# A change to a kernel

A Trainium2 kernel in raw Bass. Each change is traced through the code before it is run; then its result is given, and at the end why.

## The inputs

From the reference program:

~~~python
D_MODEL = 1024
BATCH = 1
SEQ = 256
DEPTH = 1
HEAD_DIM = 64
N_Q_HEADS = D_MODEL // HEAD_DIM
N_KV_HEADS = N_Q_HEADS // 8
WINDOW = 128
ROPE_THETA = 10000.0
ATTN_WIDTH = N_Q_HEADS * HEAD_DIM
KV_WIDTH = N_KV_HEADS * HEAD_DIM
POOL_WINDOWS = (2, 4, 8, 16)
POOL_WIDTH = D_MODEL // 2
POOL_GROUP = POOL_WIDTH // len(POOL_WINDOWS)
N_BRANCHES = 2
IN_WIDTH = ATTN_WIDTH + 2 * KV_WIDTH + POOL_WIDTH + N_BRANCHES * D_MODEL
IN_SPLITS = (ATTN_WIDTH, ATTN_WIDTH + KV_WIDTH, ATTN_WIDTH + 2 * KV_WIDTH,
             ATTN_WIDTH + 2 * KV_WIDTH + POOL_WIDTH)
N_EXPERTS = 32
TOP_K = 4
D_FF = D_MODEL
SWIGLU_LIMIT = 7.0
SWIGLU_ALPHA = 1.702
MOE_BLOCK = 256
RMS_EPS = 1e-5
MAX_POS_OFFSET = 1024
kernel_name = 'hybrid_swa_sink_pool_moe_block'
_drawn_inputs = setup_inputs
def setup_inputs(seed: int = 0) -> dict:
    key = jax.random.key(seed)
    ks = jax.random.split(key, 24)
    f32 = jnp.float32
    L = DEPTH
    def nrm(k, shape, scale):
        return jax.random.normal(k, shape, f32) * scale
    x = nrm(ks[0], (BATCH, SEQ, D_MODEL), 1.0)
    offsets = jax.random.randint(ks[1], (BATCH, 1), 0, MAX_POS_OFFSET, dtype=jnp.int32)
    positions = offsets + jnp.arange(SEQ, dtype=jnp.int32)[None, :]
    return {
        'x': x,
        'positions': positions,
        'norm_mix_g': 1.0 + nrm(ks[2], (L, D_MODEL), 0.02),
        'w_in': nrm(ks[3], (L, D_MODEL, IN_WIDTH), D_MODEL ** -0.5),
        'b_in': nrm(ks[4], (L, IN_WIDTH), 0.02),
        'attn_sinks': nrm(ks[5], (L, N_Q_HEADS), 0.5),
        'w_o_attn': nrm(ks[6], (L, ATTN_WIDTH, D_MODEL), ATTN_WIDTH ** -0.5),
        'b_o_attn': nrm(ks[7], (L, D_MODEL), 0.02),
        'w_pool_mix': nrm(ks[8], (L, len(POOL_WINDOWS), POOL_GROUP, POOL_GROUP), POOL_GROUP ** -0.5),
        'pool_scale': 1.0 + nrm(ks[9], (L, POOL_WIDTH), 0.02),
        'w_pool_up': nrm(ks[10], (L, POOL_WIDTH, D_MODEL), POOL_WIDTH ** -0.5),
        'w_out': nrm(ks[11], (L, D_MODEL, D_MODEL), D_MODEL ** -0.5),
        'norm_ffn_g': 1.0 + nrm(ks[12], (L, D_MODEL), 0.02),
        'w_router': nrm(ks[13], (L, D_MODEL, N_EXPERTS), D_MODEL ** -0.5),
        'b_router': nrm(ks[14], (L, N_EXPERTS), 0.01),
        'w_gate': nrm(ks[15], (L, N_EXPERTS, D_MODEL, D_FF), D_MODEL ** -0.5),
        'b_gate': nrm(ks[16], (L, N_EXPERTS, D_FF), 0.02),
        'w_up': nrm(ks[17], (L, N_EXPERTS, D_MODEL, D_FF), D_MODEL ** -0.5),
        'b_up': nrm(ks[18], (L, N_EXPERTS, D_FF), 0.02),
        'w_down': nrm(ks[19], (L, N_EXPERTS, D_FF, D_MODEL), D_FF ** -0.5),
        'b_down': nrm(ks[20], (L, N_EXPERTS, D_MODEL), 0.02),
        'norm_final_g': 1.0 + nrm(ks[21], (D_MODEL,), 0.02),
    }
def setup_inputs(seed=0):
    import zlib
    import numpy as np
    out = dict(_drawn_inputs(seed))
    spreads = {}
    factors = {'attn_sinks': 3.992, 'b_gate': 6.766, 'b_up': 8.0, 'b_down': 6.384, 'norm_final_g': 2.747}
    for name, (base, spread) in spreads.items():
        noise = np.random.default_rng([zlib.crc32(name.encode()), seed]).standard_normal(out[name].shape)
        drawn = base * np.exp(spread * noise) if base else spread * noise
        out[name] = jnp.asarray(drawn.astype(out[name].dtype))
    for name, factor in factors.items():
        out[name] = (out[name] * factor).astype(out[name].dtype)
    return out
~~~

## The kernel

This version passes the check below. Parts that the changes do not touch are left out, as marked.

~~~python
from contextlib import ExitStack
import concourse.bass as bass
from concourse import mybir
D = 1024
S = 256
P = 128
NT = S // P
KT = D // P
HALF = 512
NH = D // HALF
DH = 64
NQ = D // DH
NKV = NQ // 8
NPAIR = NQ // 2
ROT = DH // 2
KVW = NKV * DH
# ... lines 17 to 23 left out
NE = 32
TOPK = 4
CAP = 64
# ... lines 27 to 31 left out
RING = 12
BONUS = 7
CH_KT = 2
BPARTS = 3
CONST_COLS = {}
_at = 0
for _name, _width in (("ident", P), ("upper", P), ("slot_no", CAP), ("bias_sel", NE), ("entry_no", OVER),
                      ("upper32", NE), ("expert_no", 2), ("inv_freq", ROT), ("mask", 2 * P),
                      ("band", NG * 3 * P)):
    CONST_COLS[_name] = (_at, _at + _width)
    _at += _width
CONST_W = _at
def hybrid_block(nc, x, positions, norm_mix_g, w_in, b_in, attn_sinks, w_o_attn, b_o_attn, w_pool_mix,
# ... lines 45 to 50 stand in the diff
    ACT = mybir.ActivationFunctionType
    AX = mybir.AxisListType
    ctx = ExitStack()
    with ctx:
        def sb(name, shape, dt=f32):
            return ctx.enter_context(nc.sbuf_tensor(name, shape, dt))
        def sem(name):
            return ctx.enter_context(nc.semaphore(name))
        ring = sb("ring", [P, RING * CH_KT * D])
# ... lines 60 to 64 left out
        hT = sb("hT", [P, KT, S])
        h = sb("h", [P, NT, D])
        zq = sb("zq", [P, NT, D])
        zg = sb("zg", [P, 2, NT, D])
# ... lines 69 to 92 left out
        def cst(name, rows=P):
# ... lines 94 to 105 left out
        bias3 = kT[:, :, :, :].rearrange("p a b s -> p (a b s)").bitcast(bf16)[0:BPARTS * NE, :]
        b_dn = kpad[0:NE, :, :, :].rearrange("p a b s -> p (a b s)")
        stage = soft[0:BPARTS * NE, 0:2 * D].rearrange("p (b n) -> p b n", b=2)
        attnT = zq[:, :, :].rearrange("p t (k s) -> p (t k) s", s=S)
        pooledT = h[:, 0, :].rearrange("p (g s) -> p g s", s=S)
        mixedT = h[:, 1, :].rearrange("p (g s) -> p g s", s=S)
        pool_g = qT[:, :, :].rearrange("p (t k) s -> p t (k s)", t=NT)
# ... lines 113 to 142 left out
        bank = [ctx.enter_context(nc.psum_tensor(f"bank{n}", [P, HALF], f32)) for n in range(8)]
        G, U, Y, M = bank[0:2], bank[2:4], bank[4:6], bank[6:8]
        cols = {"kv": (D, D + 2 * KVW), "q0": (0, HALF), "q1": (HALF, D),
                "u": (D + 2 * KVW, D + 2 * KVW + POOLW)}
        g0 = IN_W - 2 * D
        for n in range(4):
            cols[f"g{n}"] = (g0 + n * HALF, g0 + (n + 1) * HALF)
# ... lines 150 to 156 stand in the diff
        def in_chunk(m):
            a, b = cols[order[m]]
            return place(m)[:, 0:KT * (b - a)].rearrange("p (k n) -> p k n", k=KT)
# ... lines 160 to 165 stand in the diff
            return n, ring[:, n * CH_KT * D:(n + 1) * CH_KT * D].rearrange("p (k n) -> p k n", k=CH_KT)
        mask_at = CONST_COLS["mask"][0]
        bonus_places = [m.rearrange("p (k n) -> p k n", k=CH_KT) for m in (
            zq[:, :, :].rearrange("p t d -> p (t d)"), zg[:, 1, :, :].rearrange("p t d -> p (t d)"),
            soft[:, 0:CH_KT * D], const_wmix[:, mask_at:mask_at + CH_KT * D], bias_zkv[:, :],
            zu_qT[:, 0:CH_KT * D], hT[:, :, :].rearrange("p k s -> p (k s)"))]
        B_ZQ, B_ZG, B_SOFT, B_CONST, B_ZKV, B_ZU, B_HT = range(BONUS)
        x_loaded = [sem(f"x_loaded{t}") for t in range(NT)]
        ident_loaded, small_loaded, wsmall_loaded = sem("ident_loaded"), sem("small_loaded"), sem("wsmall_loaded")
        g_mix_loaded, g_ffn_loaded, g_final_loaded = sem("g_mix_loaded"), sem("g_ffn_loaded"), sem("g_final_loaded")
        mix_loaded = [sem(f"mix_loaded{n}") for n in range(PLACES)]
        chunk_loaded = [sem(f"chunk_loaded{n}") for n in range(RING)]
        bonus_loaded = [sem(f"bonus_loaded{n}") for n in range(BONUS)]
        chunks_used = sem("chunks_used")
        bo_loaded, stage_loaded, bdn_loaded = sem("bo_loaded"), sem("stage_loaded"), sem("bdn_loaded")
        ones_ready, kpad_zeroed = sem("ones_ready"), sem("kpad_zeroed")
        bias3_ready = sem("bias3_ready")
# ... lines 183 to 188 stand in the diff
        kt_done, kt_copied, qt_done, qt_copied = sem("kt_done"), sem("kt_copied"), sem("qt_done"), sem("qt_copied")
        pooled_done, pooled_copied, mixed_done, mixed_copied = (
            sem("pooled_done"), sem("pooled_copied"), sem("mixed_done"), sem("mixed_copied"))
        score_done, masked, max_ready, exp_done, probs_ready = (
            sem("score_done"), sem("masked"), sem("max_ready"), sem("exp_done"), sem("probs_ready"))
# ... lines 194 to 201 stand in the diff
        top_ready, rexp_done, sel_ready, rank_done = (
            sem("top_ready"), sem("rexp_done"), sem("sel_ready"), sem("rank_done"))
        tabs_ready, cols_done, cols_ready, pos_done, oh_ready, over_done, over_ready = (
            sem("tabs_ready"), sem("cols_done"), sem("cols_ready"), sem("pos_done"), sem("oh_ready"),
            sem("over_done"), sem("over_ready"))
        pick_ready, pickw_ready, bsel_ready = sem("pick_ready"), sem("pickw_ready"), sem("bsel_ready")
        gathered, xgt_copied = sem("gathered"), sem("xgt_copied")
        gm_ready, sig_ready, um_ready, prod_ready, a_ready = (
            sem("gm_ready"), sem("sig_ready"), sem("um_ready"), sem("prod_ready"), sem("a_ready"))
        at_done, at_copied, back_done, back_copied = (
            sem("at_done"), sem("at_copied"), sem("back_done"), sem("back_copied"))
        y_copied, comb_done, comb_banks_free = (
            sem("y_copied"), sem("comb_done"), sem("comb_banks_free"))
        fin_sq, fin_root, fin_ms, fin_ready, stored = (
            sem("fin_sq"), sem("fin_root"), sem("fin_ms"), sem("fin_ready"), sem("stored"))
        def mixer_chunk_used(m):
            if m < NIN:
                return z_done, NT * (m + 1)
            if m == POOL_UP:
                return yp_done, NT * NH
            if m < WOUT:
                return ya_done, NT * (m - WO + 1)
            return out_proj_done, NT * (m - WOUT + 1)
        block = ctx.enter_context(nc.Block())
        UNITS = [(n, hp) for n in range(NT) for hp in range(NPAIR)]
        NU = len(UNITS)
        @block.sync
        def _(sp):
            for t in range(NT):
                sp.dma_start(resid[:, t, :], x[0, t * P:(t + 1) * P, :]).then_inc(x_loaded[t], 16)
                if t == 0:
                    sp.dma_start(gvec[:, :], norm_mix_g.to_broadcast([P, D])).then_inc(g_mix_loaded, 16)
            sp.dma_start(const[:, 0:P], consts[:, 0:P]).then_inc(ident_loaded, 16)
            def load_mixer(m):
                if m >= PLACES:
                    sp.wait_ge(*mixer_chunk_used(m - PLACES))
                if m < NIN:
                    a, b = cols[order[m]]
                    if m >= 3:
                        sp.wait_ge(z_ready, NT * (m - 2))
                    sp.dma_start(bias_in[:, m % 3, 0:b - a],
                                 b_in[:, a:b].to_broadcast([P, b - a])).then_inc(mix_loaded[m % PLACES], 16)
                    sp.dma_start(in_chunk(m), w_in[0, :, a:b].rearrange("(k p) n -> p k n", p=P)) \
                        .then_inc(mix_loaded[m % PLACES], 16)
                elif m == POOL_UP:
                    sp.dma_start(pool_up_sb, w_pool_up[0].rearrange("(k p) n -> p k n", p=P)) \
                        .then_inc(mix_loaded[m % PLACES], 16)
                else:
                    src, hh = (w_o_attn, m - WO) if m < WOUT else (w_out, m - WOUT)
                    sp.dma_start(half_chunk(m), src[0, :, hh * HALF:(hh + 1) * HALF]
                                 .rearrange("(k p) n -> p k n", p=P)).then_inc(mix_loaded[m % PLACES], 16)
            load_mixer(0)
            with nc.allow_non_contiguous_dma(reason="a few hundred words"):
                sp.dma_start(pos_i[:, :], positions[0].rearrange("(t p) -> p t", p=P)).then_inc(small_loaded, 16)
                sp.dma_start(pscale, pool_scale[0].rearrange("(g p) -> p g", p=P)).then_inc(small_loaded, 16)
            load_mixer(1)
            sp.dma_start(const[:, P:], consts[:, P:]).then_inc(small_loaded, 16)
            sp.dma_start(sinks, attn_sinks.to_broadcast([P, NQ])).then_inc(small_loaded, 16)
            sp.dma_start(b_rt, b_router.to_broadcast([P, NE])).then_inc(small_loaded, 16)
            load_mixer(2)
            sp.dma_start(wmix[:, :, :], w_pool_mix[0].rearrange("g c d -> c g d")).then_inc(wsmall_loaded, 16)
            sp.dma_start(w_rt[:, :, :], w_router[0].rearrange("(k p) e -> p k e", p=P)).then_inc(wsmall_loaded, 16)
# ... lines 264 to 266 left out
            def load_chunk(j, expert_a, expert_b, early=False, bonus=None):
                which, piece_no, side = j // 8, j % 8 // 2, j % 2
                e = (expert_a, expert_b)[side]
                n, dst = chunk_place(j, early)
                signal = chunk_loaded[n]
                if bonus is not None:
                    dst, signal = bonus_places[bonus], bonus_loaded[bonus]
                rows = slice(piece_no * CH_KT * P, (piece_no + 1) * CH_KT * P)
                sp.dma_start(dst, matrices[which][0, bass.ds(e, 1), rows, :]
                             .rearrange("o (k p) n -> p (o k) n", p=P)).then_inc(signal, 16)
            def chunk_free(count):
                sp.wait_ge(chunks_used, count)
                sp.nop(nofuse=True)
# ... lines 280 to 305 stand in the diff
                chunk_free(j - RING - BONUS + 1)
                load_chunk(j, 0, 1)
            for j in range(BONUS):
                chunk_free(CHUNKS + j - RING - BONUS + 1)
                load_chunk(j, 2, 3)
            with sp.Fori(1, PAIRS - 1) as i:
# ... lines 312 to 320 left out
            sp.wait_ge(over_ready, 1)
# ... lines 322 to 330 left out
            for t in range(NT):
                sp.wait_ge(fin_ready, t + 1)
                sp.dma_start(out[0, t * P:(t + 1) * P, :], h[:, t, :]).then_inc(stored, 16)
            sp.wait_ge(stored, 16 * NT)
        @block.tensor
        def _(pe):
            mm = nc.tensor.matmul
            ident = cst("ident")
            def transposes(dst, srcs, identity=ident):
# ... lines 340 to 349 stand in the diff
                for q in range(2):
                    transposes(bank[4 + 2 * t + q], [h[:, t, (4 * q + n) * P:(4 * q + n + 1) * P] for n in range(4)]) \
                        .then_inc(ht_done, 1)
            def project(m, t, kts=range(KT)):
                a, b = cols[order[m]]
                for k in kts:
# ... lines 356 to 373 stand in the diff
            project_all(3)
            pe.wait_ge(z_ready, NT * 4)
            pe.wait_ge(small_loaded, 16 * 5)
            band = cst("band").rearrange("p (g n) -> p g n", g=NG)
            for g in range(NG):
                dst = bank[6 + g // 2][:, (g % 2) * S:(g % 2 + 1) * S]
                mm(dst[:, 0:P], zu[:, 0, g * P:(g + 1) * P], band[:, g, 0:P], start=True, stop=True)
# ... lines 381 to 389 left out
            pe.wait_ge(qrot_ready, 1)
            pe.wait_ge(kt_copied, 2)
            for q in range(4):
                if q < 2:
                    dst = bank[4 + q]
                else:
                    pe.wait_ge(mixed_copied, NG if q == 2 else NG)
                    dst = bank[4 + q]
# ... lines 398 to 417 left out
            def outputs(s):
# ... lines 419 to 421 left out
                if s >= 1:
                    pe.wait_ge(o_copied, s)
                for k in range(n + 1):
                    for par in range(2):
                        last = mm(bank[7][DH * par:DH * (par + 1), (s % 4) * P:(s % 4 + 1) * P],
# ... lines 427 to 429 left out
                last.then_inc(pv_done, 1)
            for s in range(NU + 3):
# ... lines 432 to 435 left out
                for m, t, k in todo[s * per_step:(s + 1) * per_step]:
# ... lines 437 to 439 left out
                    last = project(m, t, [k])
                    if k == KT - 1:
                        last.then_inc(z_done, 1)
                if s >= 3:
                    outputs(s - 3)
            mix_arrived(POOL_UP)
            pe.wait_ge(z_ready, NT * NIN)
            for t in range(NT):
                for hh in range(NH):
                    for g in range(NG):
# ... lines 450 to 476 stand in the diff
                    transposes(bank[2 * t + q], [h[:, t, (4 * q + n) * P:(4 * q + n + 1) * P] for n in range(4)]) \
                        .then_inc(h2t_done, 1)
            for t in range(NT):
                pe.wait_ge(h2t_copied, 2 * t + 2)
                for k in range(KT):
                    last = mm(bank[4 + t][0:NE, 0:P], w_rt[:, k, :], hT[:, k, t * P:(t + 1) * P],
                              start=(k == 0), stop=(k == KT - 1))
                last.then_inc(logits_done, 1)
# ... lines 485 to 492 left out
            for t in range(NT):
                last = mm(bank[4][0:NE, 0:CAP], sel_bf[:, t, :], ones_bf[:, 0:CAP], start=(t == 0), stop=(t == NT - 1))
            last.then_inc(rank_done, 1)
            def gather(first=False):
                for k in range(KT):
                    for t in range(NT):
                        last = mm(M[k // 4][:, (k % 4) * P:(k % 4 + 1) * P], h[:, t, k * P:(k + 1) * P],
                                  pick[:, t, :, :], start=(t == 0), stop=(t == NT - 1))
                    if k % 4 == 3:
                        last.then_inc(gathered, 1)
            def overflow_places():
# ... lines 504 to 506 left out
                mm(bank[5][0:1, 32:33], ones_f[:, 0:1], over_n, start=True, stop=True).then_inc(pos_done, 1)
# ... lines 508 to 520 left out
            for q in range(2):
                for t in range(NT):
                    last = nc.tensor.transpose(bank[4][0:NE, (2 * q + t) * P:(2 * q + t + 1) * P],
                                               (rank_tab, comb_tab)[q][:, t, 0:NE], ident)
            last.then_inc(cols_done, 1)
            pe.wait_ge(bias3_ready, 2)
            def expert_pair(i, first=False):
                def weights(j):
# ... lines 529 to 531 left out
                    n, src = chunk_place(j, early=first and j < RING)
# ... lines 533 to 535 left out
                def layer(which, dst, lhs, after=None):
                    for c in range(4):
# ... lines 538 to 540 left out
                        for k in range(CH_KT):
                            kt = c * CH_KT + k
                            for hh in range(NH):
                                for side, w in ((0, wa), (1, wb)):
                                    last = mm(dst[hh][side * CAP:(side + 1) * CAP, :],
# ... lines 546 to 568 left out
                for hh in range(NH):
# ... lines 570 to 572 left out
                    if hh == 0:
                        pe.wait_ge(pickw_ready, i + 1)
                        for t in range(NT):
                            last = nc.tensor.transpose(
                                U[0][:, t * P:(t + 1) * P],
                                pickw[:, t, :, :].rearrange("p x s -> p (x s)"), ident)
                        last.then_inc(back_done, 1)
# ... lines 580 to 586 left out
                for t in range(NT):
                    for hh in range(NH):
                        sl = slice(hh * HALF, (hh + 1) * HALF)
                        if t == 0:
                            pe.wait_ge(y_copied, i * 2 + hh + 1)
                        last = mm((M, U)[t][hh][:, :], back[:, t * P:(t + 1) * P], y_sb[:, sl],
                                  start=True, stop=not first)
                        if first:
                            last = mm((M, U)[t][hh][:, :], rank_cols[:, 1, t * P:(t + 1) * P], b_dn[:, sl],
                                      start=False, stop=True)
                        last.then_inc(comb_done, 1)
# ... lines 598 to 606 left out
        def _(act):
            def copy(dst, src):
                return nc.scalar.activation(dst, src, ACT.Copy)
            nc.scalar.preload_act_table(ACT.Sqrt)
            for t in range(NT):
                act.wait_ge(x_loaded[t], 16)
                nc.scalar.activation(h[:, t, :], resid[:, t, :], ACT.Square, accum_out=ssq[:, t:t + 1]) \
# ... lines 614 to 631 stand in the diff
                     bank[6 + q][:, :].rearrange("p (g s) -> p g s", g=2)).then_inc(pooled_copied, 1)
            for g in range(NG):
                act.wait_ge(mixed_done, g // 2 * 2 + 2)
                nc.scalar.activation(mixedT[:, g, :], bank[6 + g // 2][:, (g % 2) * S:(g % 2 + 1) * S],
# ... lines 636 to 641 left out
            def exps(s):
# ... lines 643 to 645 left out
                for par in range(2):
                    sl = probs[:, s % 3, par * keys:(par + 1) * keys]
# ... lines 648 to 650 left out
            def pt_copy(s):
# ... lines 652 to 655 left out
                copy(pT[:, s % 2, 0:2 * P * (n + 1)], bank[6][:, 0:2 * P * (n + 1)]).then_inc(pt_copied, 1)
            def o_copy(s):
                n, hp = UNITS[s]
                act.wait_ge(pv_done, s + 1)
                copy(attnT[:, hp, n * P:(n + 1) * P], bank[7][:, (s % 4) * P:(s % 4 + 1) * P]).then_inc(o_copied, 1)
            for s in range(NU + 3):
                if s < NU:
                    exps(s)
                if 2 <= s < NU + 2:
# ... lines 665 to 679 stand in the diff
                    .then_inc(sq_done, 1)
                act.wait_ge(ms_ready, NT + t + 1)
                nc.scalar.activation(rms[:, t:t + 1], ms[:, t:t + 1], ACT.Sqrt).then_inc(root_done, 1)
            for q in range(4):
                act.wait_ge(h2t_done, q + 1)
                copy(hT[:, 4 * (q % 2):4 * (q % 2) + 4, (q // 2) * P:(q // 2 + 1) * P],
                     bank[q][:, :].rearrange("p (k s) -> p k s", k=4)).then_inc(h2t_copied, 1)
            for t in range(NT):
                act.wait_ge(logits_done, t + 1)
                copy(lgT[:, t, :], bank[4 + t][0:NE, 0:P]).then_inc(logits_copied, 1)
# ... lines 690 to 699 left out
            def expert_pair(i):
# ... lines 701 to 705 left out
                for hh in range(NH):
# ... lines 707 to 709 left out
                    if hh == 0:
                        act.wait_ge(back_done, i + 1)
                        copy(back[:, :], U[0][:, 0:S]).then_inc(back_copied, 1)
                act.wait_ge(chunks_used, i * CHUNKS + CHUNKS)
                for hh in range(NH):
                    copy(y_sb[:, hh * HALF:(hh + 1) * HALF], Y[hh][:, :]).then_inc(y_copied, 1)
# ... lines 716 to 732 left out
        def _(dve):
            v = nc.vector
            seq = [0]
            def link(ins):
                seq[0] += 1
                ins.then_inc(dve_seq, 1)
                dve.wait_ge(dve_seq, seq[0])
            def norm(t, n, ready):
                dve.wait_ge(sq_done, n)
                v.tensor_scalar(ms[:, t:t + 1], ssq[:, t:t + 1], 1.0 / D, EPS, ALU.mult, ALU.add) \
                    .then_inc(ms_ready, 1)
                dve.wait_ge(root_done, n)
# ... lines 745 to 753 stand in the diff
                link(v.tensor_scalar(ang[:, t, :], cst("inv_freq"), posf[:, t:t + 1], None, ALU.mult))
            MAGIC = 12582912.0
            link(v.tensor_scalar(rk, ang, 0.15915494309189535, MAGIC, ALU.mult, ALU.add))
            link(v.tensor_scalar(rk, rk, MAGIC, None, ALU.subtract))
            for part in (6.28125, 0.0019350051879882812, 3.0199159819305583e-07):
                link(v.scalar_tensor_tensor(ang, rk, -part, ang, ALU.mult, ALU.add))
# ... lines 760 to 762 left out
            v.tensor_scalar(rk, rk, 1.5707963267948966, None, ALU.add).then_inc(ang_ready, 1)
# ... lines 764 to 767 left out
            def take_z(m, t):
                dve.wait_ge(z_done, NT * m + t + 1)
                a, b = cols[order[m]]
                v.tensor_tensor(z_dst[order[m]](t), bank[2 * (m % 2) + t][:, 0:b - a], bias_in[:, m % 3, 0:b - a],
                                ALU.add).then_inc(z_ready, 1)
            def rope(src, heads, dst, t):
                def wide(table):
                    return table[:, t, None, :].to_broadcast([P, 2 * heads, ROT])
                s4 = src.rearrange("p (a r) -> p a r", r=ROT)
                sn = tmp[:, 0:heads * DH]
                link(v.tensor_tensor(sn.rearrange("p (a r) -> p a r", r=ROT), s4, wide(sin_t), ALU.mult))
                link(v.tensor_tensor(s4, s4, wide(cos_t), ALU.mult))
                s_ = src.rearrange("p (a c r) -> p a c r", c=2, r=ROT)
                n_ = sn.rearrange("p (a c r) -> p a c r", c=2, r=ROT)
                link(v.tensor_tensor(dst[:, :, 0, :], s_[:, :, 0, :], n_[:, :, 1, :], ALU.subtract))
# ... lines 783 to 788 stand in the diff
            for t in range(NT):
                k4 = kpad[:, t, :, :].rearrange("p (g r) (c d) -> p g r c d", g=NKV, c=2)
# ... lines 791 to 807 stand in the diff
                n, hp = UNITS[s]
                keys = P * (n + 1)
                pr = probs[:, s % 3, 0:2 * keys].rearrange("p (a k) -> p a k", a=2)
                dve.wait_ge(score_done, s + 1)
                mask = cst("mask")[:, 2 * P - keys:2 * P]
                for par in range(2):
                    ins = v.scalar_tensor_tensor(pr[:, par, :],
                                                 bank[4 + s % 2][:, par * keys:(par + 1) * keys],
                                                 DH ** -0.5, mask, ALU.mult, ALU.add)
                ins.then_inc(masked, 1)
# ... lines 818 to 822 left out
                v.tensor_tensor(esink, snk, mx, ALU.subtract).then_inc(max_ready, 1)
            def soft_b(s):
# ... lines 825 to 829 left out
                for par in range(2):
                    sl = probs[:, s % 3, par * keys:(par + 1) * keys]
                    ins = v.tensor_scalar(sl, sl, rden[:, par:par + 1], None, ALU.mult)
                ins.then_inc(probs_ready, 1)
            done_per_step = -(-((NIN - 5) * NT * KT) // NU)
            taken = 5 * NT
            for s in range(NU):
# ... lines 837 to 839 left out
                soft_b(s)
                while taken < NT * NIN and (taken - 5 * NT + 1) * KT <= s * done_per_step:
                    take_z(taken // NT, taken % NT)
                    taken += 1
# ... lines 844 to 849 stand in the diff
                for hh in range(NH):
                    sl = slice(hh * HALF, (hh + 1) * HALF)
                    dve.wait_ge(yp_done, 2 * t + hh + 1)
                    v.tensor_tensor(pool_g[:, t, sl], bank[2 * t + hh][:, :], zg[:, 1, t, sl], ALU.mult) \
                        .then_inc(dve_seq, 1)
                    seq[0] += 1
            dve.wait_ge(dve_seq, seq[0])
            for t in range(NT):
# ... lines 858 to 893 stand in the diff
                dve.wait_ge(lt_done, t + 1)
                link(v.tensor_tensor(lg[:, t, :], bank[6 + t][:, 0:NE], b_rt, ALU.add))
                link(v.max(v8[:, t, :], lg[:, t, :]))
                v.tensor_scalar(neg_top[:, t:t + 1], v8[:, t, 0:1], -1.0, None, ALU.mult).then_inc(top_ready, 1)
# ... lines 898 to 923 left out
            for lv in range(LEVELS):
                ins = v.tensor_scalar(over_in[:, lv:lv + 1], bank[4][0:NE, 0:1], float(CAP * (lv + 1)), None,
                                      ALU.is_gt)
            ins.then_inc(tabs_ready, 1)
# ... lines 928 to 967 left out
            def expert_pair(i, first=False):
# ... lines 969 to 982 left out
                for hh in range(NH):
                    sl = slice(hh * HALF, (hh + 1) * HALF)
# ... lines 985 to 994 left out
                for n in range(4):
                    t, hh = n // 2, n % 2
                    sl = slice(hh * HALF, (hh + 1) * HALF)
# ... lines 998 to 1019 left out
        def _(pool):
# ... lines 1021 to 1043 left out
def shape_constants():
    import numpy as np
    def at(name):
# ... lines 1047 to 1056 left out
        for blk, (src, t0) in enumerate(((0, 0), (0, P), (P, P))):
# ... lines 1058 to 1089 left out
~~~

## The check

Each version is built for the chip and then run in the instruction-level simulator with its race detector on. The run must end, and the outputs must be finite and agree with the reference within bounds. A version can fail by a data race, a semaphore race, a deadlock, NaN or inf, wrong values, a read of memory that it has not written, or a refusal by the build. The simulator fills memory that was never written with NaN and refuses most reads of bytes that still belong to an earlier tile.

## Change 1, to the kernel above

~~~diff
--- before.py
+++ after.py
@@ -45,6 +45,7 @@
                  pool_scale, w_pool_up, w_out, norm_ffn_g, w_router, b_router, w_gate, b_gate, w_up,
                  b_up, w_down, b_down, norm_final_g, consts, out):
     f32 = mybir.dt.float32
+    f32r = mybir.dt.float32r
     bf16 = mybir.dt.bfloat16
     i32 = mybir.dt.int32
     ALU = mybir.AluOpType
@@ -150,7 +151,7 @@
         order = ["kv", "q0", "q1", "u", "g0", "g1", "g2", "g3"]
         NIN = len(order)
         POOL_UP, WO, WOUT, MIXN = NIN, NIN + 1, NIN + 3, NIN + 5
-        PLACES = RING * CH_KT * D // (KT * HALF)
+        PLACES = 4
         PW = KT * HALF
         def place(m):
             return ring[:, (m % PLACES) * PW:(m % PLACES + 1) * PW]
@@ -160,6 +161,35 @@
         def half_chunk(m):
             return place(m).rearrange("p (k n) -> p k n", k=KT)
         pool_up_sb = place(POOL_UP).rearrange("p (k n) -> p k n", k=NG)
+        def f32r_at(name, words, base, shift=0):
+            addr = nc.lookup_mls(base).memorylocations[0].addr + 4 * shift
+            return nc.alloc_sbuf_tensor_at(name, [P, words], f32r, offset=addr).ap()
+        def by_tokens(ap):
+            return ap.rearrange("p (k s) -> p k s", s=S)
+        GRAN = 1024
+        SLOTS = 4
+        w_low_all = f32r_at("w_low", PLACES * PW, ring)
+        x_high = by_tokens(f32r_at("x_high", KT * S, ring, PLACES * PW))
+        x_low = by_tokens(f32r_at("x_low", KT * S, ring, PLACES * PW + KT * S))
+        w_high_all = f32r_at("w_high", SLOTS * GRAN, ring, PLACES * PW + 2 * KT * S)
+        m_high = by_tokens(f32r_at("m_high", KT * S, hT))
+        m_low = by_tokens(f32r_at("m_low", KT * S, zq))
+        PIECES = []
+        first_piece = {}
+        for m in list(range(5)) + list(range(WO, MIXN)):
+            first_piece[m] = len(PIECES)
+            width = cols[order[m]][1] - cols[order[m]][0] if m < NIN else HALF
+            PIECES += [(m, c) for c in range(KT * width // GRAN)]
+        NP_IN = first_piece[WO]
+        def piece_views(n):
+            m, c = PIECES[n]
+            width = cols[order[m]][1] - cols[order[m]][0] if m < NIN else HALF
+            nk = GRAN // width
+            at = (m % PLACES) * PW + c * GRAN
+            return (range(c * nk, (c + 1) * nk), ring[:, at:at + GRAN],
+                    w_high_all[:, n % SLOTS * GRAN:(n % SLOTS + 1) * GRAN], w_low_all[:, at:at + GRAN])
+        def mixer_loaded(m):
+            return mix_loaded[m % PLACES], sum(32 if n < NIN else 16 for n in range(m % PLACES, m + 1, PLACES))
         FIRST = 2
         def chunk_place(j, early=False):
             n = (j + FIRST - (0 if early else BONUS)) % RING
@@ -183,6 +213,9 @@
         dve_seq, act_seq = sem("dve_seq"), sem("act_seq")
         sq_done, root_done, ms_ready, h_ready = sem("sq_done"), sem("root_done"), sem("ms_ready"), sem("h_ready")
         ht_done, ht_copied = sem("ht_done"), sem("ht_copied")
+        w_high_ready, w_low_ready, w_high_used = sem("w_high_ready"), sem("w_low_ready"), sem("w_high_used")
+        ht_high_ready, ht_low_ready = sem("ht_high_ready"), sem("ht_low_ready")
+        at_high_ready, at_low_ready = sem("at_high_ready"), sem("at_low_ready")
         z_done, z_ready = sem("z_done"), sem("z_ready")
         ang_ready, sin_ready = sem("ang_ready"), sem("sin_ready")
         krot_ready, qrot_ready = sem("krot_ready"), sem("qrot_ready")
@@ -194,8 +227,8 @@
         pt_done, pt_copied, pv_done, o_copied = sem("pt_done"), sem("pt_copied"), sem("pv_done"), sem("o_copied")
         gates_ready, yp_done, ya_done, merged_ready = (
             sem("gates_ready"), sem("yp_done"), sem("ya_done"), sem("merged_ready"))
-        mt_done, mt_copied, out_proj_done, x1_ready = (
-            sem("mt_done"), sem("mt_copied"), sem("out_proj_done"), sem("x1_ready"))
+        mt_done, mt_high_ready, mt_low_ready, out_proj_done, x1_ready = (
+            sem("mt_done"), sem("mt_high_ready"), sem("mt_low_ready"), sem("out_proj_done"), sem("x1_ready"))
         h2_ready, h2t_done, h2t_copied, logits_done, logits_copied, lt_done = (
             sem("h2_ready"), sem("h2t_done"), sem("h2t_copied"), sem("logits_done"),
             sem("logits_copied"), sem("lt_done"))
@@ -280,26 +313,27 @@
             def load_first(*js):
                 for j in js:
                     n = chunk_place(j, early=True)[0] // 2
-                    last = max(m for m in range(MIXN) if m % PLACES == n)
-                    sp.wait_ge(*mixer_chunk_used(last))
+                    if n == PLACES:
+                        sp.wait_ge(ya_done, NT * NH)
+                    elif n > PLACES:
+                        sp.wait_ge(out_proj_done, NT * NH)
+                    else:
+                        sp.wait_ge(*mixer_chunk_used(max(m for m in range(MIXN) if m % PLACES == n)))
                     load_chunk(j, 0, 1, early=True)
             def load_bonus(b):
                 load_chunk(RING + b, 0, 1, bonus=b)
-            load_first(0, 1)
             sp.wait_ge(pv_done, NU)
             sp.wait_ge(z_ready, NT * NIN)
             load_bonus(B_ZKV)
             load_bonus(B_CONST)
-            load_first(2, 3, 4, 5)
-            sp.wait_ge(bias3_ready, 2)
-            load_bonus(B_SOFT)
-            load_first(6, 7)
-            sp.wait_ge(ya_done, NT * NH)
-            load_bonus(B_ZQ)
+            load_first(0, 1, 2, 3, 6, 7)
             sp.wait_ge(merged_ready, NT * NH)
             load_bonus(B_ZG)
             load_bonus(B_ZU)
-            load_first(8, 9, 10, 11)
+            sp.wait_ge(bias3_ready, 2)
+            load_bonus(B_SOFT)
+            load_first(4, 5, 8, 9, 10, 11)
+            load_bonus(B_ZQ)
             sp.wait_ge(logits_done, NT)
             load_bonus(B_HT)
             for j in range(RING + BONUS, CHUNKS):
@@ -340,10 +374,8 @@
                 for n, src in enumerate(srcs):
                     last = nc.tensor.transpose(dst[:, n * P:(n + 1) * P], src, identity)
                 return last
-            mix_seen = [0] * PLACES
             def mix_arrived(m):
-                mix_seen[m % PLACES] += 32 if m < NIN else 16
-                pe.wait_ge(mix_loaded[m % PLACES], mix_seen[m % PLACES])
+                pe.wait_ge(*mixer_loaded(m))
             pe.wait_ge(ident_loaded, 16)
             for t in range(NT):
                 pe.wait_ge(h_ready, t + 1)
@@ -356,18 +388,32 @@
                     last = mm(bank[2 * (m % 2) + t][:, 0:b - a], hT[:, k, t * P:(t + 1) * P], in_chunk(m)[:, k, :],
                               start=(k == 0), stop=(k == KT - 1))
                 return last
+            def split_piece(n, dst, x_hi, x_lo, ts=range(NT), done=None):
+                kts, _, high, low = piece_views(n)
+                high = high.rearrange("p (k n) -> p k n", k=len(kts))
+                low = low.rearrange("p (k n) -> p k n", k=len(kts))
+                pe.wait_ge(w_low_ready, n + 1)
+                for t in ts:
+                    x = slice(t * P, (t + 1) * P)
+                    for kk, k in enumerate(kts):
+                        mm(dst(t), x_lo[:, k, x], high[:, kk, :], start=(k == 0), stop=False)
+                        ins = mm(dst(t), x_hi[:, k, x], high[:, kk, :], start=False, stop=False)
+                        if t == NT - 1 and k == kts[-1]:
+                            ins.then_inc(w_high_used, 1)
+                        ins = mm(dst(t), x_hi[:, k, x], low[:, kk, :], start=False, stop=(k == KT - 1))
+                        if k == KT - 1:
+                            ins.then_inc(done, 1)
             def project_all(m):
-                mix_arrived(m)
                 if m >= 2:
                     pe.wait_ge(z_ready, NT * (m - 1))
-                for t in range(NT):
-                    if m == 0:
-                        pe.wait_ge(ht_copied, 2 * t + 2)
-                    last = project(m, t)
-                    last.then_inc(z_done, 1)
+                a, b = cols[order[m]]
+                for n in range(first_piece[m], first_piece[m + 1] if m < 4 else NP_IN):
+                    split_piece(n, lambda t: bank[2 * (m % 2) + t][:, 0:b - a], x_high, x_low, done=z_done)
+            pe.wait_ge(ht_low_ready, 2 * NT)
             project_all(0)
             project_all(1)
             pe.wait_ge(krot_ready, 1)
+            pe.wait_ge(ht_copied, 2 * NT)
             for t in range(NT):
                 transposes(bank[4 + t], [kpad[:, t, n, :] for n in range(2 * NKV)]).then_inc(kt_done, 1)
             project_all(2)
@@ -450,27 +496,27 @@
                         last = mm(bank[2 * t + hh][:, :], mixedT[:, g, t * P:(t + 1) * P],
                                   pool_up_sb[:, g, hh * HALF:(hh + 1) * HALF], start=(g == 0), stop=(g == NG - 1))
                     last.then_inc(yp_done, 1)
+            def merged_transposed(hh):
+                for t in range(NT):
+                    pe.wait_ge(merged_ready, 2 * hh + t + 1)
+                    transposes(bank[2 * t + hh],
+                               [zg[:, 0, t, (4 * hh + n) * P:(4 * hh + n + 1) * P] for n in range(4)]) \
+                        .then_inc(mt_done, 1)
+            pe.wait_ge(at_low_ready, 2)
             pe.wait_ge(o_copied, NU)
-            for hh in range(NH):
-                mix_arrived(WO + hh)
-                for t in range(NT):
-                    for k in range(KT):
-                        last = mm(bank[4 + 2 * t + hh][:, :], attnT[:, k, t * P:(t + 1) * P],
-                                  half_chunk(WO + hh)[:, k, :], start=(k == 0), stop=(k == KT - 1))
-                    last.then_inc(ya_done, 1)
-            for q in range(4):
-                hh, t = q // 2, q % 2
-                pe.wait_ge(merged_ready, q + 1)
-                transposes(bank[2 * t + hh], [zg[:, 0, t, (4 * hh + n) * P:(4 * hh + n + 1) * P] for n in range(4)]) \
-                    .then_inc(mt_done, 1)
-            pe.wait_ge(mt_copied, 4)
-            for hh in range(NH):
-                mix_arrived(WOUT + hh)
-                for t in range(NT):
-                    for k in range(KT):
-                        last = mm(bank[4 + 2 * t + hh][:, :], hT[:, k, t * P:(t + 1) * P],
-                                  half_chunk(WOUT + hh)[:, k, :], start=(k == 0), stop=(k == KT - 1))
-                    last.then_inc(out_proj_done, 1)
+            for n in range(NP_IN, first_piece[WOUT]):
+                hh = PIECES[n][0] - WO
+                split_piece(n, lambda t: bank[4 + 2 * t + hh][:, :], x_high, x_low, done=ya_done)
+                if n == first_piece[WOUT] - 2:
+                    merged_transposed(0)
+            for n in range(first_piece[WOUT], first_piece[WOUT + 1]):
+                pe.wait_ge(mt_low_ready, 2 if n < first_piece[WOUT] + 2 else 4)
+                split_piece(n, lambda t: bank[4 + 2 * t][:, :], m_high, m_low, done=out_proj_done)
+                if n == first_piece[WOUT]:
+                    merged_transposed(1)
+            for t in range(NT):
+                for n in range(first_piece[WOUT + 1], len(PIECES)):
+                    split_piece(n, lambda t: bank[4 + 2 * t + 1][:, :], m_high, m_low, ts=[t], done=out_proj_done)
             for t in range(NT):
                 pe.wait_ge(h2_ready, t + 1)
                 for q in range(2):
@@ -614,18 +660,33 @@
                     .then_inc(sq_done, 1)
                 act.wait_ge(ms_ready, t + 1)
                 nc.scalar.activation(rms[:, t:t + 1], ms[:, t:t + 1], ACT.Sqrt).then_inc(root_done, 1)
+            def w_high(*pieces):
+                for n in pieces:
+                    _, raw, high, _ = piece_views(n)
+                    act.wait_ge(*mixer_loaded(PIECES[n][0]))
+                    if n >= SLOTS:
+                        act.wait_ge(w_high_used, n - SLOTS + 1)
+                    copy(high, raw).then_inc(w_high_ready, 1)
             for t in range(NT):
                 for q in range(2):
                     act.wait_ge(ht_done, 2 * t + q + 1)
+                    copy(x_high[:, 4 * q:4 * q + 4, t * P:(t + 1) * P],
+                         bank[4 + 2 * t + q][:, :].rearrange("p (k s) -> p k s", k=4)).then_inc(ht_high_ready, 1)
+            w_high(0, 1, 2, 3)
+            for t in range(NT):
+                for q in range(2):
+                    act.wait_ge(ht_low_ready, 2 * t + q + 1)
                     copy(hT[:, 4 * q:4 * q + 4, t * P:(t + 1) * P],
                          bank[4 + 2 * t + q][:, :].rearrange("p (k s) -> p k s", k=4)).then_inc(ht_copied, 1)
             act.wait_ge(ang_ready, 1)
             nc.scalar.activation(sin_t, ang, ACT.Sin).then_inc(sin_ready, 1)
             nc.scalar.activation(cos_t, rk, ACT.Sin).then_inc(sin_ready, 1)
+            w_high(4, 5, 6, 7, 8, 9)
             for t in range(NT):
                 act.wait_ge(kt_done, t + 1)
                 copy(kT[:, :, :, t * P:(t + 1) * P],
                      bank[4 + t][:, :].rearrange("p (g r s) -> p g r s", g=NKV, r=2)).then_inc(kt_copied, 1)
+            w_high(*range(10, NP_IN))
             for q in range(2):
                 act.wait_ge(pooled_done, 2 * q + 2)
                 copy(pooledT[:, 2 * q:2 * q + 2, :],
@@ -665,15 +726,25 @@
                     pt_copy(s - 2)
                 if s >= 3:
                     o_copy(s - 3)
+                if NU - SLOTS <= s < NU:
+                    w_high(NP_IN + s - (NU - SLOTS))
+            act.wait_ge(o_copied, NU)
+            for q in range(2):
+                copy(x_high[:, 4 * q:4 * q + 4, :], attnT[:, 4 * q:4 * q + 4, :]).then_inc(at_high_ready, 1)
             act.wait_ge(z_ready, NT * NIN)
             for br in (1, 0):
                 for t in range(NT):
                     nc.scalar.activation(zg[:, br, t, :], zg[:, br, t, :], ACT.Sigmoid).then_inc(gates_ready, 1)
-            for q in range(4):
-                hh, t = q // 2, q % 2
-                act.wait_ge(mt_done, q + 1)
-                copy(hT[:, 4 * hh:4 * hh + 4, t * P:(t + 1) * P],
-                     bank[2 * t + hh][:, :].rearrange("p (k s) -> p k s", k=4)).then_inc(mt_copied, 1)
+            def merged_high(hh):
+                for t in range(NT):
+                    act.wait_ge(mt_done, 2 * hh + t + 1)
+                    copy(m_high[:, 4 * hh:4 * hh + 4, t * P:(t + 1) * P],
+                         bank[2 * t + hh][:, :].rearrange("p (k s) -> p k s", k=4)).then_inc(mt_high_ready, 1)
+            w_high(*range(NP_IN + SLOTS, NP_IN + 11))
+            merged_high(0)
+            w_high(NP_IN + 11)
+            merged_high(1)
+            w_high(*range(NP_IN + 12, len(PIECES)))
             for t in range(NT):
                 act.wait_ge(x1_ready, NT + t + 1)
                 nc.scalar.activation(h[:, t, :], resid[:, t, :], ACT.Square, accum_out=ssq[:, t:t + 1]) \
@@ -745,9 +816,23 @@
                 link(v.reciprocal(rstd[:, t:t + 1], rms[:, t:t + 1]))
                 v.scalar_tensor_tensor(h[:, t, :], resid[:, t, :], rstd[:, t:t + 1], gvec[:, :],
                                        ALU.mult, ALU.mult).then_inc(ready, 1)
+            def w_low(*pieces):
+                for n in pieces:
+                    _, raw, high, low = piece_views(n)
+                    dve.wait_ge(w_high_ready, n + 1)
+                    v.tensor_tensor(low, raw, high.bitcast(f32), ALU.subtract).then_inc(w_low_ready, 1)
+            def low_of_bank(dst, src, high, ready):
+                v.tensor_tensor(dst, src[:, :].rearrange("p (k s) -> p k s", k=4), high.bitcast(f32),
+                                ALU.subtract).then_inc(ready, 1)
             dve.wait_ge(g_mix_loaded, 16)
             for t in range(NT):
                 norm(t, t + 1, h_ready)
+            for t in range(NT):
+                for q in range(2):
+                    at = (slice(None), slice(4 * q, 4 * q + 4), slice(t * P, (t + 1) * P))
+                    dve.wait_ge(ht_high_ready, 2 * t + q + 1)
+                    low_of_bank(x_low[at], bank[4 + 2 * t + q], x_high[at], ht_low_ready)
+            w_low(0, 1, 2, 3)
             dve.wait_ge(small_loaded, 16 * 5)
             link(v.tensor_copy(posf, pos_i[:, :]))
             for t in range(NT):
@@ -783,6 +868,7 @@
                 return v.tensor_tensor(dst[:, :, 1, :], s_[:, :, 1, :], n_[:, :, 0, :], ALU.add)
             for t in range(NT):
                 take_z(0, t)
+            w_low(4, 5)
             dve.wait_ge(z_ready, NT)
             dve.wait_ge(sin_ready, 2)
             dve.wait_ge(kpad_zeroed, 1)
@@ -791,17 +877,21 @@
                 link(rope(zkv[:, t, 0:KVW], NKV, k4[:, :, 0, 0, :].rearrange("p g (c r) -> p g c r", c=2), t))
                 last = v.tensor_copy(k4[:, :, 1, 1, :], k4[:, :, 0, 0, :])
             last.then_inc(krot_ready, 1)
-            for m in (1, 2):
-                for t in range(NT):
-                    take_z(m, t)
+            w_low(6, 7)
+            for t in range(NT):
+                take_z(1, t)
+            w_low(8, 9, 10, 11)
+            for t in range(NT):
+                take_z(2, t)
+            w_low(12, 13)
             dve.wait_ge(z_ready, NT * 3)
-            for t in range(NT):
-                ins = rope(zq[:, t, :], NQ, zq[:, t, :].rearrange("p (a c r) -> p a c r", c=2, r=ROT), t)
-                if t < NT - 1:
-                    link(ins)
-                    take_z(3, 0)
-            take_z(3, 1)
-            ins.then_inc(qrot_ready, 1)
+            link(rope(zq[:, 0, :], NQ, zq[:, 0, :].rearrange("p (a c r) -> p a c r", c=2, r=ROT), 0))
+            w_low(14, 15)
+            for t in range(NT):
+                take_z(3, t)
+            rope(zq[:, 1, :], NQ, zq[:, 1, :].rearrange("p (a c r) -> p a c r", c=2, r=ROT), 1) \
+                .then_inc(qrot_ready, 1)
+            w_low(16, 17)
             for t in range(NT):
                 take_z(4, t)
             def soft_a(s):
@@ -844,6 +934,22 @@
             while taken < NT * NIN:
                 take_z(taken // NT, taken % NT)
                 taken += 1
+            w_low(NP_IN, NP_IN + 1)
+            for q in range(2):
+                dve.wait_ge(at_high_ready, q + 1)
+                v.tensor_tensor(x_low[:, 4 * q:4 * q + 4, :], attnT[:, 4 * q:4 * q + 4, :],
+                                x_high[:, 4 * q:4 * q + 4, :].bitcast(f32), ALU.subtract).then_inc(at_low_ready, 1)
+            w_low(NP_IN + 2, NP_IN + 3)
+            def split_bias(n, q):
+                rows = slice(0, q * NE)
+                ins = v.tensor_copy(bias3[rows, n * D:(n + 1) * D], stage[rows, n, :])
+                if q > 1:
+                    link(ins)
+                    rows = slice(0, (q - 1) * NE)
+                    link(v.tensor_tensor(stage[rows, n, :], stage[rows, n, :],
+                                         bias3[rows, n * D:(n + 1) * D], ALU.subtract))
+                else:
+                    ins.then_inc(bias3_ready, 1)
             dve.wait_ge(bo_loaded, 16)
             for t in range(NT):
                 dve.wait_ge(gates_ready, t + 1)
@@ -858,36 +964,46 @@
                 dve.wait_ge(gates_ready, NT + t + 1)
                 link(v.tensor_tensor(zg[:, 1, t, :], zg[:, 0, t, :], b_oa, ALU.mult))
                 link(v.tensor_tensor(pool_g[:, t, :], pool_g[:, t, :], zg[:, 1, t, :], ALU.add))
-            def split_bias(n):
-                for q in range(BPARTS, 0, -1):
-                    rows = slice(0, q * NE)
-                    part = bias3[rows, n * D:(n + 1) * D]
-                    ins = v.tensor_copy(part, stage[rows, n, :])
-                    if q > 1:
-                        link(ins)
-                        rows = slice(0, (q - 1) * NE)
-                        link(v.tensor_tensor(stage[rows, n, :], stage[rows, n, :],
-                                             bias3[rows, n * D:(n + 1) * D], ALU.subtract))
-                ins.then_inc(bias3_ready, 1)
+            def merge(hh):
+                sl = slice(hh * HALF, (hh + 1) * HALF)
+                for t in range(NT):
+                    dve.wait_ge(ya_done, 2 * hh + t + 1)
+                    link(v.tensor_tensor(zg[:, 0, t, sl], bank[4 + 2 * t + hh][:, :], zg[:, 0, t, sl], ALU.mult))
+                    v.tensor_tensor(zg[:, 0, t, sl], zg[:, 0, t, sl], pool_g[:, t, sl], ALU.add) \
+                        .then_inc(merged_ready, 1)
+            def merged_low(hh):
+                for t in range(NT):
+                    at = (slice(None), slice(4 * hh, 4 * hh + 4), slice(t * P, (t + 1) * P))
+                    dve.wait_ge(mt_high_ready, 2 * hh + t + 1)
+                    low_of_bank(m_low[at], bank[2 * t + hh], m_high[at], mt_low_ready)
+            w_low(NP_IN + 4, NP_IN + 5)
             dve.wait_ge(stage_loaded, 16 * 2 * BPARTS)
-            for q in range(4):
-                if q % 2 == 0:
-                    split_bias(q // 2)
-                hh, t = q // 2, q % 2
+            split_bias(0, 3)
+            split_bias(0, 2)
+            w_low(NP_IN + 6, NP_IN + 7)
+            merge(0)
+            split_bias(0, 1)
+            w_low(NP_IN + 8, NP_IN + 9)
+            merged_low(0)
+            merge(1)
+            w_low(NP_IN + 10, NP_IN + 11)
+            merged_low(1)
+            split_bias(1, 3)
+            w_low(NP_IN + 12, NP_IN + 13)
+            split_bias(1, 2)
+            w_low(NP_IN + 14, NP_IN + 15)
+            split_bias(1, 1)
+            dve.wait_ge(g_ffn_loaded, 16)
+            def add_mixer(hh, t):
                 sl = slice(hh * HALF, (hh + 1) * HALF)
-                dve.wait_ge(ya_done, q + 1)
-                link(v.tensor_tensor(zg[:, 0, t, sl], bank[4 + 2 * t + hh][:, :], zg[:, 0, t, sl], ALU.mult))
-                v.tensor_tensor(zg[:, 0, t, sl], zg[:, 0, t, sl], pool_g[:, t, sl], ALU.add) \
-                    .then_inc(merged_ready, 1)
-            for q in range(4):
-                hh, t = q // 2, q % 2
-                sl = slice(hh * HALF, (hh + 1) * HALF)
-                dve.wait_ge(out_proj_done, q + 1)
+                dve.wait_ge(out_proj_done, 2 * hh + t + 1)
                 v.tensor_tensor(resid[:, t, sl], resid[:, t, sl], bank[4 + 2 * t + hh][:, :], ALU.add) \
                     .then_inc(x1_ready, 1)
-            dve.wait_ge(x1_ready, 4)
-            dve.wait_ge(g_ffn_loaded, 16)
-            for t in range(NT):
+            for t in range(NT):
+                add_mixer(0, t)
+            for t in range(NT):
+                add_mixer(1, t)
+                dve.wait_ge(x1_ready, NT + t + 1)
                 norm(t, NT + t + 1, h2_ready)
             dve.wait_ge(ones_ready, 4)
             for t in range(NT):
~~~

### Trace

1. The hunks, in order.
- `f32r` is named; `PLACES` drops from 6 to 4.
- New float32r tensors by `alloc_sbuf_tensor_at`: `w_low`, `x_high`, `x_low`, `w_high` over `ring`, `m_high` over `hT`, `m_low` over `zq`; `PIECES`, `piece_views`, `mixer_loaded`.
- Nine new semaphores; `mt_copied` goes.
- SP: `load_first` waits and the load order change.
- PE: `split_piece` (three f32r matmuls per k) serves m = 0..4 and the `w_o_attn`/`w_out` products; `merged_transposed`.
- ACT: `w_high`, `x_high` and `m_high` copies.
- DVE: `w_low`, `low_of_bank`, reordered `take_z`, rope, `split_bias`, `merge`, `add_mixer`.

2. Layout in words. `ring` holds 12·2·1024 = 24576, PW = 4096. Places take 0..16383, `x_high` 16384..18431 (expert chunk 8), `x_low` 18432..20479 (chunk 9), `w_high` 20480..24575 (chunks 10, 11). The total fits exactly; no space is added. `w_low` overwrites the raw weights in place.

3. Pieces. m=0 is 256 wide: pieces 0, 1, four k each. m=1: 2..5, m=2: 6..9, m=3: 10..13, m=4: 14..17, so NP_IN = 18. WO = 9: 18..21, m=10: 22..25, WOUT = 11: 26..29, m=12: 30..33. ACT covers 0..3, 4..9, 10..17, 18..21 (s = 12..15), 22..28, 29, 30..33; DVE covers 0..33 in order. `mixer_loaded` gives 32 for m=0..3, 64 for 4..7, 80 for 8..11, 96 for 12, matching two DMAs for m < 8 and one after.

4. Operands. The new DVE subtracts have either two SBUF inputs from partition 0 or one PSUM input. The matmuls take f32r on both sides, N ≤ 512, with `start` only on the first instruction at k = 0, one group per bank. The Trainium skill, PSUM page, mentions float32r matmuls on trn2. ACT and DVE write `w_high`, `w_low`, `x_*`, `m_*` under those names before PE reads them: `w_low_ready` n+1, `ht_low_ready` 4, `at_low_ready` 2, `mt_low_ready` 2/4, each behind the matching high semaphore. Whether the builder accepts the aliases is not decided by printed lines.

5. Input phase: a cycle? ACT `w_high(2,3)` needs m=1 loaded, which SP issues with no wait. `w_high(4,5)` needs `w_high_used` 1, 2, from `project_all(0)`, which needs only `ht_low_ready` 4 and `w_low(0,1)`. `w_high(6..9)` needs pieces 2..5 used; `project_all(1)` needs `w_low(4,5)`, which DVE issues after `take_z(0)` and before its rope. PE then waits on `krot_ready`, which DVE raises before `w_low(6,7)`. The `kT` copies follow, then `w_high(10..13)` after pieces 6..9, `w_high(14..17)` after load 4 (`z_done` 2, `z_ready` 4) and pieces 10..13. `project_all(3)` needs `z_ready` 4 and `w_low(10..13)`, neither behind `take_z(3)`. DVE `w_low(14,15)` precedes `take_z(3)` and needs pieces 10, 11 used, which is reachable. `w_low(16,17)` follows `qrot_ready`. The place of `project_all(4)` on PE is left out. No cycle in the printed lines.

6. Banks 4..7 after the first transposes now have three readers. ACT's `x_high` copy precedes DVE by `ht_high_ready`; ACT's `hT` copy follows by `ht_low_ready`. The `kpad` transposes into banks 4, 5 wait on `ht_copied` 4, which covers all of them. Closed.

7. Slot and place reuse. `w_high` slot n waits on `w_high_used` n−3, raised by PE after `w_low_ready`, so DVE's read is covered too. In the last loop pieces 30..33 hold four distinct slots and are used for t=0 then t=1; ACT's highest wait is 30, met by piece 29. Place reloads: m=4..11 wait on `z_done` NT·(m−3), m=12 on `yp_done` 4. ACT `w_high(18)` at s=12 needs load 9, behind `z_done` 12 (m=5 finished). With 48 steps at 3 per s that comes at s=5; load 6 needs `z_ready` 8, load 7 needs 10, load 8 needs `z_done` 10. All come early, provided lines 264 to 266, which are left out, issue these loads in order.

8. Attention output. `x_high` is overwritten after ACT has seen `w_high_used` 18; that matmul follows the last `x_lo` read, and the final `x_hi`·`low` matmul is covered by `o_copied` 16 through `pv_done`, since the Trainium skill's TensorE page states that matmuls complete in program order. PE writes banks 4, 6 then 5, 7 after `o_copied` and `at_low_ready`, which DVE raises after its softmax loop. `w_high(22..28)` needs load 10 (`z_done` 14), load 11 (`z_done` 16) and pieces 18..24 used. `merged_transposed(0)` comes after piece 24; it needs `merge(0)`, after `w_low(24,25)`, and `w_high(25)` needs only piece 21. It writes banks 0, 2, whose `pool_g` readers finished at `dve.wait_ge(dve_seq, seq[0])`.

9. Tail order. PE piece 25, then piece 26 waits on `mt_low_ready` 2. DVE: `w_low(26,27)` needs pieces 22, 23 used; `merged_low(0)` needs `merged_high(0)`, after `w_high(28)` (piece 24 used). `merge(1)` needs `ya_done` 4 from piece 25. `w_low(28,29)` needs `w_high(29)`, which precedes `merged_high(1)`. Pieces 26, 27 read k = 0..3, pieces 28, 29 wait for 4. `w_high(30..33)` needs load 12 and pieces 26..29. It runs through. Banks 4, 6 are rewritten after `merged_ready` 2, banks 5, 7 after `merged_ready` 4. `out_proj_done` counts (hh0,t0), (hh0,t1), (hh1,t0), (hh1,t1), as `add_mixer` expects.

10. Aliases of `hT` and `zq`. `m_high` is written after `mt_done`, behind all `project` reads of `hT` on PE. `m_low` over `attnT` follows `at_low_ready` 2 through PE and `mt_high_ready`. The later `hT` copies follow `h2t_done`, behind the out-projection matmuls.

11. SP loads. With FIRST = 2: j=0,1 go to place 1 (`ya_done` 2), j=2,3 to place 2 (`ya_done` 4), j=6,7 to chunks 8, 9 (`ya_done` 4), j=4,5 to place 3 (`out_proj_done` 2), j=8,9 to `w_high` and j=10,11 to place 0 (`out_proj_done` 4). Each is the last reader's count. `B_ZQ` follows `out_proj_done` 4, covering `m_low`. `B_SOFT` waits on `bias3_ready` 2. The `stage` load lines are left out.

12. `split_bias`. The order q = 3, 2, 1 per n is kept; each q > 1 call links both instructions, and q = 1 raises `bias3_ready` once per n. `bias3` over `kT` is written after `at_high_ready`, behind the attention. `norm` for t waits on `x1_ready` 3, then 4, covering both halves. `qrot_ready` follows a linked first rope.

13. Values. x·w = lo·hi + hi·hi + hi·lo drops only lo·lo; if the f32r write does not round, low is zero.

14. Forecast. No cycle, unordered pair or wrong count shows in the printed lines. The riskiest new access is the expert DMA into chunks 8..11 and `zq` over the f32r aliases, closed by `ya_done` 4 and `out_proj_done` 4. What remains open is the build's treatment of aliased float32r tensors and the omitted lines. A pass is expected.

Verdict before the run: it passes the check (chance of passing: 62 in 100).

### Result

The version passed the check.

## Why change 1 passed

A near version failed with a data race:

~~~text
PsumBankConflict: PSUM bank conflict (core 0): Activation READ(bank4) and the earlier DVE READ(bank4) both use PSUM bank 4, partitions 0-31, and nothing orders them: the earlier instruction is DVE instruction #7 and engine Activation is only synchronized with DVE instructions through #6.
Prior Instruction I-2610 : DVE TensorTensor wait:S[ht_high_ready]>=1 out=[dt.float32r@x_low_51_set:[[2048, 128], [256, 4], [1, 128]]] in=[dt.float32@bank4_set:[[512, 128], [1, 512]], dt.float32@x_high_50_set:[[2048, 128], [256, 4], [1, 128]]] op=AluOpType.subtract  update:S[ht_low_ready]++1
[cut]
~~~

From that version to this one:

~~~diff
--- before.py
+++ after.py
@@ -676,4 +676,5 @@
             for t in range(NT):
                 for q in range(2):
+                    act.wait_ge(ht_low_ready, 2 * t + q + 1)
                     copy(hT[:, 4 * q:4 * q + 4, t * P:(t + 1) * P],
                          bank[4 + 2 * t + q][:, :].rearrange("p (k s) -> p k s", k=4)).then_inc(ht_copied, 1)
~~~

The change gives banks 4..7 a second reading engine after the first transposes. ACT copies each bank to `x_high`, DVE's `low_of_bank` reads it behind `ht_high_ready`, and ACT reads it again for `hT`. The line `act.wait_ge(ht_low_ready, 2 * t + q + 1)` puts that second ACT read behind DVE's subtract on the same bank, with counts 1..4 for banks 4..7.

The near version lacks that wait. Between the two ACT loops stands only `w_high(0, 1, 2, 3)`, which waits on DMA loads and, as `n >= SLOTS` is false, on nothing else. ACT knew DVE through #6, likely the six instructions of the two `norm` calls, seen by way of `h_ready` and `ht_done`. I-2610, DVE #7, is the first `low_of_bank`, on bank 4. The other party, Activation READ(bank4), is likely the first `hT` copy.

The rule comes from the Trainium skill's page "PSUM — Partial Sum Buffer": two engines on one bank and quadrant at once collide, reads against reads included, and colliding readers mostly get wrong data. The message agrees. In the original kernel the `hT` copy needed only `ht_done`, because no printed DVE line read those transposes. The later `kpad` transposes into banks 4 and 5 wait on `ht_copied` 4, which covers all three reads. Behaviour on the chip: not run.

The trace in hindsight. Step 6 decided it: it placed ACT's `hT` copy behind `ht_low_ready`, the wait whose absence fails the near version. Step 14 named the expert DMAs over the aliases as riskiest; the run evidence points instead at the shared bank read of step 6.

Steps 5, 7 and 11 rested on left-out lines: the place of `project_all(4)`, the later mixer loads, PE's `per_step`, and the `stage` load. Step 13 left open how a float32r write rounds. The pass settles, for the build and the simulator, that the aliased float32r tensors are accepted, the omitted lines close no cycle, and the values stay in bounds. Rounding on the chip: not run.

To carry over. When a change adds a second engine as reader of a PSUM bank, list every ACT and DVE read of that bank and find what orders each pair on different engines that shares a quadrant (here a semaphore), whichever reads first; two such reads need ordering as much as a read and a write.
